# MoE expert stage: turning the hidden activations on VectorE in 32×32 blocks, with the column order of the gate/up products and the related semaphores rearranged to match

A Trainium2 kernel in raw Bass, reviewed for correctness before it was run.

## The reference

~~~python
import jax, jax.numpy as jnp
from jax import lax
import numpy as np
D_MODEL = 1024
BATCH = 1
SEQ = 256
DEPTH = 2
DEC_BATCH = 8
DEC_SEQ = 1
PAST_LEN = 1024
PAGE_SIZE = 128
N_POOL_LAYERS = (DEPTH + 1) // 2
N_NSA_LAYERS = DEPTH // 2
POOL_WINDOWS = (2, 4, 8, 16)
N_POOL_GROUPS = len(POOL_WINDOWS)
POOL_GROUP = D_MODEL // N_POOL_GROUPS
POOL_BUF = max(POOL_WINDOWS) - 1
N_HEADS = 16
HEAD_DIM = D_MODEL // N_HEADS
N_KV_HEADS = 4
GQA = N_HEADS // N_KV_HEADS
CMP_BLOCK = 32
SLC_BLOCK = 64
SLC_TOPK = 16
WINDOW = 512
Q_BLOCK = 64
N_BRANCH = 3
KV_W = N_KV_HEADS * HEAD_DIM
Q_W = N_HEADS * HEAD_DIM
NSA_IN_COLS = Q_W + 6 * KV_W + N_BRANCH * N_HEADS
FORCE_BONUS = 1000.0
D_FF = 3584
N_EXPERTS = 8
TOP_K = 2
EPS = 1e-6
NEG = -1e30
kernel_name = 'pool_nsa_hybrid_decode_step'
def rmsnorm(x, g):
    xf = x.astype(jnp.float32)
    y = xf * lax.rsqrt(jnp.mean(xf * xf, axis=-1, keepdims=True) + EPS)
    return (y * g.astype(jnp.float32)).astype(x.dtype)
def alibi_slopes():
    h = jnp.arange(1, N_HEADS + 1, dtype=jnp.float32)
    return jnp.exp2(-8.0 * h / N_HEADS).reshape(N_KV_HEADS, GQA)
def masked_softmax(s, mask, axes):
    s = jnp.where(mask, s, NEG)
    m = jnp.max(s, axis=axes, keepdims=True)
    p = jnp.where(mask, jnp.exp(s - m), 0.0)
    return p / jnp.maximum(jnp.sum(p, axis=axes, keepdims=True), 1e-30)
def pool_mix(h, buf, w_pool, pool_scale):
    B, Q, D = h.shape
    P = buf.shape[1]
    full = jnp.concatenate([buf, h], axis=1)
    c = jnp.pad(jnp.cumsum(full.astype(jnp.float32), axis=1), ((0, 0), (1, 0), (0, 0)))
    end = P + 1 + jnp.arange(Q)
    c_end = c[:, end]
    parts = []
    for g, w in enumerate(POOL_WINDOWS):
        sl = slice(g * POOL_GROUP, (g + 1) * POOL_GROUP)
        start = jnp.maximum(end - w, 0)
        cnt = (end - start).astype(jnp.float32)[None, :, None]
        parts.append((c_end[..., sl] - c[:, start, sl]) / cnt)
    pooled = (jnp.concatenate(parts, axis=-1) - h.astype(jnp.float32)).astype(h.dtype)
    mixed = jnp.einsum('bqgc,gce->bqge', pooled.reshape(B, Q, N_POOL_GROUPS, POOL_GROUP), w_pool)
    y = mixed.reshape(B, Q, D) * pool_scale
    return y, full[:, -POOL_BUF:]
def nsa_project(h, w_in):
    B, L, _ = h.shape
    z = h @ w_in
    q = z[..., :Q_W].reshape(B, L, N_KV_HEADS, GQA, HEAD_DIM)
    kv = z[..., Q_W:Q_W + 6 * KV_W].reshape(B, L, 6, N_KV_HEADS, HEAD_DIM)
    gates = jax.nn.sigmoid(z[..., Q_W + 6 * KV_W:].astype(jnp.float32)).reshape(B, L, N_BRANCH, N_KV_HEADS, GQA)
    return q, kv, gates
def compress(x, w_cmp):
    B, L = x.shape[:2]
    nc = L // CMP_BLOCK
    xb = x[:, :nc * CMP_BLOCK].reshape(B, nc, CMP_BLOCK, N_KV_HEADS, HEAD_DIM)
    return jnp.einsum('bnckd,ck->bnkd', xb, w_cmp)
def to_slc_blocks(x):
    B, L = x.shape[:2]
    ns = -(-L // SLC_BLOCK)
    x = jnp.pad(x, ((0, 0), (0, ns * SLC_BLOCK - L), (0, 0), (0, 0)))
    return x.reshape(B, ns, SLC_BLOCK, N_KV_HEADS, HEAD_DIM).transpose(0, 3, 1, 2, 4)
def nsa_attend(q, gates, q_pos, kc, vc, ks, vs, kw, vw, w_pos):
    f32 = jnp.float32
    scale = HEAD_DIM ** -0.5
    slopes = alibi_slopes()
    tq = q_pos.astype(f32)
    B, Q = q.shape[:2]
    nc = kc.shape[1]
    c_idx = jnp.arange(nc)
    c_end = (c_idx + 1) * CMP_BLOCK - 1
    c_mid = c_idx.astype(f32) * CMP_BLOCK + (CMP_BLOCK - 1) / 2
    s_c = jnp.einsum('bqkgd,bckd->bkgqc', q, kc, preferred_element_type=f32) * scale \
        - slopes[:, :, None, None] * (tq[:, None] - c_mid[None, :])
    p_c = masked_softmax(s_c, c_end[None, :] <= q_pos[:, None], -1)
    o_c = jnp.einsum('bkgqc,bckd->bqkgd', p_c, vc)
    ns = ks.shape[2]
    r = SLC_BLOCK // CMP_BLOCK
    imp = jnp.pad(p_c.sum(axis=2), ((0, 0), (0, 0), (0, 0), (0, ns * r - nc)))
    imp = imp.reshape(B, N_KV_HEADS, Q, ns, r).sum(-1)
    blk = q_pos // SLC_BLOCK
    j = jnp.arange(ns)[None, :]
    valid = j <= blk[:, None]
    forced = (j == 0) | (j == blk[:, None]) | (j == blk[:, None] - 1)
    score = jnp.where(valid, imp + jnp.where(forced, FORCE_BONUS, 0.0), -1.0)
    _, idx = lax.top_k(score, min(SLC_TOPK, ns))
    gather = jax.vmap(jax.vmap(lambda blocks, ids: blocks[ids]))
    gk = gather(ks, idx)
    gv = gather(vs, idx)
    pos = idx[..., None] * SLC_BLOCK + jnp.arange(SLC_BLOCK)
    dist = (tq[:, None, None] - pos.astype(f32))[:, :, None]
    s_s = jnp.einsum('bqkgd,bkqnsd->bkgqns', q, gk, preferred_element_type=f32) * scale \
        - slopes[:, :, None, None, None] * dist
    mask_s = (pos <= q_pos[:, None, None])[:, :, None]
    p_s = masked_softmax(s_s, mask_s, (-2, -1))
    o_s = jnp.einsum('bkgqns,bkqnsd->bqkgd', p_s, gv)
    wp = w_pos[None, :]
    tp = q_pos[:, None]
    s_w = jnp.einsum('bqkgd,bwkd->bkgqw', q, kw, preferred_element_type=f32) * scale \
        - slopes[:, :, None, None] * (tq[:, None] - w_pos.astype(f32)[None, :])
    mask_w = (wp <= tp) & (tp - wp < WINDOW) & (wp >= 0)
    p_w = masked_softmax(s_w, mask_w, -1)
    o_w = jnp.einsum('bkgqw,bwkd->bqkgd', p_w, vw)
    o = gates[:, :, 0, :, :, None] * o_c + gates[:, :, 1, :, :, None] * o_s + gates[:, :, 2, :, :, None] * o_w
    return o.astype(q.dtype)
def nsa_prompt(h, w_in, w_cmp_k, w_cmp_v, w_o):
    B, L, _ = h.shape
    q, kv, gates = nsa_project(h, w_in)
    kc = compress(kv[:, :, 0], w_cmp_k)
    vc = compress(kv[:, :, 1], w_cmp_v)
    ks = to_slc_blocks(kv[:, :, 2])
    vs = to_slc_blocks(kv[:, :, 3])
    kwp = jnp.pad(kv[:, :, 4:6], ((0, 0), (WINDOW, 0), (0, 0), (0, 0), (0, 0)))
    nqb = L // Q_BLOCK
    qb = q.reshape(B, nqb, Q_BLOCK, N_KV_HEADS, GQA, HEAD_DIM).transpose(1, 0, 2, 3, 4, 5)
    gb = gates.reshape(B, nqb, Q_BLOCK, N_BRANCH, N_KV_HEADS, GQA).transpose(1, 0, 2, 3, 4, 5)
    def one_block(args):
        qi, gi, i = args
        t0 = i * Q_BLOCK
        q_pos = t0 + jnp.arange(Q_BLOCK)
        band = lax.dynamic_slice_in_dim(kwp, t0, WINDOW + Q_BLOCK, axis=1)
        w_pos = t0 - WINDOW + jnp.arange(WINDOW + Q_BLOCK)
        return nsa_attend(qi, gi, q_pos, kc, vc, ks, vs, band[:, :, 0], band[:, :, 1], w_pos)
    o = lax.map(one_block, (qb, gb, jnp.arange(nqb)))
    o = o.transpose(1, 0, 2, 3, 4, 5).reshape(B, L, Q_W)
    wb = min(WINDOW, L)
    return o @ w_o, kv[:, :, :4], kv[:, L - wb:, 4:6]
def nsa_sample(h, past, win_buf, w_in, w_cmp_k, w_cmp_v, w_o):
    B, Q, _ = h.shape
    q, kv, gates = nsa_project(h, w_in)
    P = past.shape[1]
    full = jnp.concatenate([past, kv[:, :, :4]], axis=1)
    kc = compress(full[:, :, 0], w_cmp_k)
    vc = compress(full[:, :, 1], w_cmp_v)
    ks = to_slc_blocks(full[:, :, 2])
    vs = to_slc_blocks(full[:, :, 3])
    wb = win_buf.shape[1]
    win = jnp.concatenate([win_buf, kv[:, :, 4:6]], axis=1)
    w_pos = P - wb + jnp.arange(wb + Q)
    q_pos = P + jnp.arange(Q)
    o = nsa_attend(q, gates, q_pos, kc, vc, ks, vs, win[:, :, 0], win[:, :, 1], w_pos)
    keep = min(WINDOW, wb + Q)
    return o.reshape(B, Q, Q_W) @ w_o, kv[:, :, :4], win[:, wb + Q - keep:]
def swiglu(h, wg, wu, wd):
    return (jax.nn.silu(h @ wg) * (h @ wu)) @ wd
def moe(h, w_router, wg, wu, wd):
    logits = (h @ w_router).astype(jnp.float32)
    top_v, top_i = lax.top_k(logits, TOP_K)
    wts = jax.nn.softmax(top_v, axis=-1)
    gate = jnp.sum(jax.nn.one_hot(top_i, N_EXPERTS, dtype=jnp.float32) * wts[..., None], axis=-2)
    acc = jnp.zeros(h.shape, jnp.float32)
    for e in range(N_EXPERTS):
        acc = acc + gate[..., e, None] * swiglu(h, wg[e], wu[e], wd[e])
    return acc.astype(h.dtype)
def setup_inputs(seed: int = 0) -> dict:
    key = jax.random.key(seed)
    k = jax.random.split(key, 24)
    f32 = jnp.float32
    n_pages = PAST_LEN // PAGE_SIZE
    n_used = DEC_BATCH * n_pages
    n_phys = n_used + n_used // 4
    win_buf = min(WINDOW, PAST_LEN)
    def nrm(kk, shape, s):
        return jax.random.normal(kk, shape, f32) * s
    page_table = jax.random.permutation(k[5], n_phys)[:n_used].astype(jnp.int32).reshape(DEC_BATCH, n_pages)
    return {
        'x_prompt': nrm(k[0], (BATCH, SEQ, D_MODEL), 1.0),
        'x_sample': nrm(k[1], (DEC_BATCH, DEC_SEQ, D_MODEL), 1.0),
        'state_pool': nrm(k[2], (N_POOL_LAYERS, DEC_BATCH, POOL_BUF, D_MODEL), 1.0),
        'cache_kv': nrm(k[3], (N_NSA_LAYERS, n_phys, PAGE_SIZE, 4, N_KV_HEADS, HEAD_DIM), 1.0),
        'state_win': nrm(k[4], (N_NSA_LAYERS, DEC_BATCH, win_buf, 2, N_KV_HEADS, HEAD_DIM), 1.0),
        'page_table': page_table,
        'norm_mix': 1.0 + nrm(k[6], (DEPTH, D_MODEL), 0.05),
        'w_pool': nrm(k[7], (N_POOL_LAYERS, N_POOL_GROUPS, POOL_GROUP, POOL_GROUP), POOL_GROUP ** -0.5),
        'pool_scale': 0.5 + nrm(k[8], (N_POOL_LAYERS, D_MODEL), 0.05),
        'w_nsa_in': nrm(k[9], (N_NSA_LAYERS, D_MODEL, NSA_IN_COLS), D_MODEL ** -0.5),
        'w_cmp_k': (1.0 + nrm(k[10], (N_NSA_LAYERS, CMP_BLOCK, N_KV_HEADS), 0.1)) / CMP_BLOCK,
        'w_cmp_v': (1.0 + nrm(k[11], (N_NSA_LAYERS, CMP_BLOCK, N_KV_HEADS), 0.1)) / CMP_BLOCK,
        'w_nsa_out': nrm(k[12], (N_NSA_LAYERS, Q_W, D_MODEL), Q_W ** -0.5),
        'norm_ffn': 1.0 + nrm(k[13], (DEPTH, D_MODEL), 0.05),
        'w_ffn_gate': nrm(k[14], (N_POOL_LAYERS, D_MODEL, D_FF), D_MODEL ** -0.5),
        'w_ffn_up': nrm(k[15], (N_POOL_LAYERS, D_MODEL, D_FF), D_MODEL ** -0.5),
        'w_ffn_down': nrm(k[16], (N_POOL_LAYERS, D_FF, D_MODEL), D_FF ** -0.5),
        'w_router': nrm(k[17], (N_NSA_LAYERS, D_MODEL, N_EXPERTS), D_MODEL ** -0.5),
        'w_moe_gate': nrm(k[18], (N_NSA_LAYERS, N_EXPERTS, D_MODEL, D_FF), D_MODEL ** -0.5),
        'w_moe_up': nrm(k[19], (N_NSA_LAYERS, N_EXPERTS, D_MODEL, D_FF), D_MODEL ** -0.5),
        'w_moe_down': nrm(k[20], (N_NSA_LAYERS, N_EXPERTS, D_FF, D_MODEL), D_FF ** -0.5),
        'norm_final': 1.0 + nrm(k[21], (D_MODEL,), 0.05),
    }
def reference(x_prompt, x_sample, state_pool, cache_kv, state_win, page_table,
              norm_mix, w_pool, pool_scale, w_nsa_in, w_cmp_k, w_cmp_v, w_nsa_out,
              norm_ffn, w_ffn_gate, w_ffn_up, w_ffn_down,
              w_router, w_moe_gate, w_moe_up, w_moe_down, norm_final):
    xp, xs = x_prompt, x_sample
    pool_p, pool_s, kv_p, kv_s, win_p, win_s = [], [], [], [], [], []
    for i in range(DEPTH):
        j = i // 2
        hp = rmsnorm(xp, norm_mix[i])
        hs = rmsnorm(xs, norm_mix[i])
        if i % 2 == 0:
            yp, sp = pool_mix(hp, hp[:, :0], w_pool[j], pool_scale[j])
            ys, ss = pool_mix(hs, state_pool[j], w_pool[j], pool_scale[j])
            pool_p.append(sp)
            pool_s.append(ss)
        else:
            yp, kp, wp = nsa_prompt(hp, w_nsa_in[j], w_cmp_k[j], w_cmp_v[j], w_nsa_out[j])
            past = cache_kv[j, page_table]
            past = past.reshape(page_table.shape[0], -1, 4, N_KV_HEADS, HEAD_DIM)
            ys, ksn, wsn = nsa_sample(hs, past, state_win[j], w_nsa_in[j], w_cmp_k[j], w_cmp_v[j], w_nsa_out[j])
            kv_p.append(kp)
            kv_s.append(ksn)
            win_p.append(wp)
            win_s.append(wsn)
        xp = xp + yp
        xs = xs + ys
        hp = rmsnorm(xp, norm_ffn[i])
        hs = rmsnorm(xs, norm_ffn[i])
        if i % 2 == 0:
            xp = xp + swiglu(hp, w_ffn_gate[j], w_ffn_up[j], w_ffn_down[j])
            xs = xs + swiglu(hs, w_ffn_gate[j], w_ffn_up[j], w_ffn_down[j])
        else:
            xp = xp + moe(hp, w_router[j], w_moe_gate[j], w_moe_up[j], w_moe_down[j])
            xs = xs + moe(hs, w_router[j], w_moe_gate[j], w_moe_up[j], w_moe_down[j])
    y_prompt = rmsnorm(xp, norm_final)
    y_sample = rmsnorm(xs, norm_final)
    return (y_prompt, y_sample, jnp.stack(pool_p), jnp.stack(pool_s), jnp.stack(kv_p), jnp.stack(kv_s), jnp.stack(win_p), jnp.stack(win_s))
_drawn_inputs = setup_inputs
def setup_inputs(seed=0):
    import zlib
    import numpy as np
    out = dict(_drawn_inputs(seed))
    spreads = {}
    factors = {'w_cmp_k': 8.0, 'w_cmp_v': 6.163}
    for name, (base, spread) in spreads.items():
        noise = np.random.default_rng([zlib.crc32(name.encode()), seed]).standard_normal(out[name].shape)
        drawn = base * np.exp(spread * noise) if base else spread * noise
        out[name] = __import__('jax').numpy.asarray(drawn.astype(out[name].dtype))
    for name, factor in factors.items():
        out[name] = (out[name] * factor).astype(out[name].dtype)
    return out
~~~

## The kernel before

This version passed the check below.

Parts that the change does not touch are left out, as marked.

~~~python
from contextlib import ExitStack
import numpy as np
import concourse.bass as bass
from concourse import mybir
F32 = mybir.dt.float32
I32 = mybir.dt.int32
U32 = mybir.dt.uint32
ALU = mybir.AluOpType
ACT = mybir.ActivationFunctionType
AX = mybir.AxisListType.X
P = 128
D = 1024
NC = D // P
TP = 256
TS = 8
T = TP + TS
EPS = 1e-6
NEG = -1e30
POOL_WINDOWS = (2, 4, 8, 16)
POOL_BUF = 15
NH, NKV, GQA, HD = 16, 4, 4, 64
KVW = NKV * HD
QW = NH * HD
PAST = 1024
PAGE = 128
NPAGE = PAST // PAGE
CMP = 32
NCMP_P = TP // CMP
NCMP_D = PAST // CMP
SLC = 64
NSLC_D = PAST // SLC
WIN = 512
FORCE = 1000.0
SCALE = HD ** -0.5
DFF = 3584
NE = 8
FG = 512
NG = DFF // FG
FS = FG // P
NSLOT = 7
TILE = NC * FG
TT = T // 3
CT = 32
NT = 3
BAND0 = P + POOL_BUF + 1
BAND = BAND0 + P + 2 * TS
CAP = NT * CT
ITEM_TILES = (3, 2, 3, 3, 2, 3, 3, 2)
LT = ITEM_TILES[-1]
OFFSETS = (0, 64, 128, 192, 256, 96, 160, 224)
NR = len(OFFSETS)
NTC = 3
MAXI = NE + 8
DENSE_TILES = 3 * NG
USES_BEFORE = 4
LOOP0 = NE - 1
GATE, UP, DOWN = range(3)
NK = 8
EXPERT_TILES = 3 * NK
PART_AT = (0, 2048)
PART_W = (512, 384)
PART_R = (4, 3)
HW = sum(PART_W)
SLOPES = np.exp2(-8.0 * np.arange(1, NH + 1, dtype=np.float32) / NH).astype(np.float32)
# ... lines 65 to 106 left out
def pool_band(w):
# ... lines 108 to 112 left out
    before[TS:] = np.repeat(np.eye(TS), POOL_BUF, axis=0) * np.tile(np.arange(POOL_BUF) >= POOL_BUF + 1 - w, TS)[:, None] / w
# ... lines 114 to 120 left out
class Steps:
    def __init__(self, eng, sem):
        self.eng, self.sem, self.n, self.per, self.it = eng, sem, 0, 0, None
    def __call__(self, ins):
        ins.then_inc(self.sem, 1)
        self.n += 1
    def settle(self):
        if self.it is None:
            self.eng.wait_ge(self.sem, self.n)
        else:
            self.eng.wait_ge(self.sem, self.it * self.per + self.n)
    def loop(self, it, per):
        self.it, self.per, self.start = it, per, self.n
# ... lines 134 to 140 left out
def build(nc, x_prompt, x_sample, state_pool, cache_kv, state_win, page_table, norm_mix, w_pool, pool_scale,
# ... lines 142 to 146 left out
    with ctx:
        def sb(name, shape, dt=F32):
            return ctx.enter_context(nc.sbuf_tensor(name, shape, dt))
        def sem(name):
            return ctx.enter_context(nc.semaphore(name))
# ... lines 152 to 156 left out
        cst = sb("cst", [P, n_const])
        def K(name, rows=P):
            a, n = cols[name]
            return cst[0:rows, a:a + n]
# ... lines 161 to 177 left out
        AR = 15800
        arena = sb("arena", [P, AR])
        banks = ctx.enter_context(nc.psum_tensor("banks", [P, 8, 512], F32))
# ... lines 181 to 209 left out
        KC_, VC_, KS_, VS_, KW_, VW_ = range(6)
# ... lines 211 to 222 left out
        KEY_SLOT = (5, 6, 0, 1, 2, 3)
        kpart = [ring[:, KEY_SLOT[p], :].rearrange("p (i c n) -> p i c n", i=4, c=4) for p in range(6)]
        VALUE_SLOT = (5, 6, 0, 1, 2, 3)
        VALUE_CHUNK = (0, 1, 2, 3, 8, 4, 9, 5, 10, 6, 11, 7)
# ... lines 227 to 232 left out
        KT = kt_f.rearrange("p (s i t) -> p s i t", s=2, i=4)
# ... lines 234 to 236 left out
        PR = kt_f.rearrange("p (s r t) -> p s r t", s=8, r=2)
        PT = [arena[:, at:at + 512] for at in (0, 512, 6 * T, 10 * T)]
        pc_turned = arena[:, 0:512]
        pst = pst_f.rearrange("p (s n r) -> p s n r", s=8, n=4)
        NEG_MAX, SUM, INV_SUM, WEIGHT = range(4)
# ... lines 242 to 260 left out
        Y_PAIRS = (0, 2, 4)
# ... lines 262 to 266 left out
        h_rows = nc.dram_tensor("h_rows", (T, D), F32).ap()
# ... lines 268 to 276 left out
        kv_in = [sem(f"kv_in{k}") for k in range(12)]
        stage_in = [sem(f"stage_in{i}") for i in range(3)]
        stored, rows_moved = sem("stored"), sem("rows_moved")
        g_in, rows_ready = sem("g_in"), sem("rows_ready")
        xt_ps, xt_act, xt_dve, tok_sums, tok_root, vec_ps, vec_sb, wkT_ps, wkT_sb, wb_ready = (
            sem(n) for n in ("xt_ps", "xt_act", "xt_dve", "tok_sums", "tok_root", "vec_ps", "vec_sb", "wkT_ps", "wkT_sb",
                             "wb_ready"))
        sq_ready, sq_added, ms_ready, rms_ready, h_ready = (sem(n) for n in (
            "sq_ready", "sq_added", "ms_ready", "rms_ready", "h_ready"))
        band_ready, pool_ps, pool_act, pool_dve, mixed, pool_added = (sem(n) for n in ("band_ready", "pool_ps", "pool_act", "pool_dve", "mixed", "pool_added"))
        gu_ps, silu_done, hid_done, down_ps, ffn_added = (sem(n) for n in (
            "gu_ps", "silu_done", "hid_done", "down_ps", "ffn_added"))
        proj_ps, gate_scaled, proj_dve, nat_ps, nat_act, nat_dve, gates_ps, gate_e, gates_ready = (sem(n) for n in (
            "proj_ps", "gate_scaled", "proj_dve", "nat_ps", "nat_act", "nat_dve", "gates_ps", "gate_e", "gates_ready"))
        qz_zero, qz_ready, cp_ready, vcp_ps, vcp_sb, rep_ps, vcz_ready, cs_ps, cs_in, cs_exp, cs_w = (
            sem(n) for n in ("qz_zero", "qz_ready", "cp_ready", "vcp_ps", "vcp_sb", "rep_ps", "vcz_ready", "cs_ps",
                             "cs_in", "cs_exp", "cs_w"))
        kt_ps, kt_act, kt_dve, sc_done, comp_ps, comp_read, picked_all, xc_ps, kc_act, kc_dve, kc_used = (sem(n) for n in (
            "kt_ps", "kt_act", "kt_dve", "sc_done", "comp_ps", "comp_read", "picked_all", "xc_ps", "kc_act", "kc_dve", "kc_used"))
        dec_max, dec_exp, imp_in, imp_ps, gd_ps, dec_sum, dec_scaled, cr_sb, vd_ps = (sem(n) for n in (
            "dec_max", "dec_exp", "imp_in", "imp_ps", "gd_ps", "dec_sum", "dec_scaled", "cr_sb", "vd_ps"))
        ps_ps, ps_in, ps_max, ps_exp, pw_ready, pt_ps, pt_sb, pv_done, o_sb = (sem(n) for n in (
            "ps_ps", "ps_in", "ps_max", "ps_exp", "pw_ready", "pt_ps", "pt_sb", "pv_done", "o_sb"))
        pdt_ps, pdt_sb, od_sb, wo_ps, wo_added = (sem(n) for n in ("pdt_ps", "pdt_sb", "od_sb", "wo_ps", "wo_added"))
        xn_ps, xn_act, xn_dve, lg_ps, top_gap, top_exp, sel_ready, pos_ps, table_ready = (sem(n) for n in (
            "xn_ps", "xn_act", "xn_dve", "lg_ps", "top_gap", "top_exp", "sel_ready", "pos_ps", "table_ready"))
        P_ready, G_ready, xe_ps, xe_sb, tile_used, mgu_ps, msilu, mhid, mt_ps, mt_sb = (sem(n) for n in (
            "P_ready", "G_ready", "xe_ps", "xe_sb", "tile_used", "mgu_ps", "msilu", "mhid", "mt_ps", "mt_sb"))
        gt_ps, gt_sb, yn_sb, so_ps, so_added, yt_ps, y_ready, y_stored = (sem(n) for n in (
            "gt_ps", "gt_sb", "yn_sb", "so_ps", "so_added", "yt_ps", "y_ready",
            "y_stored"))
        od_nat, odt_ps = sem("od_nat"), sem("odt_ps")
        xw_ready, rt_ps, xn_norm = sem("xw_ready"), sem("rt_ps"), sem("xn_norm")
        rows_sb, xg_in, xe_half = sem("rows_sb"), sem("xg_in"), sem("xe_half")
        ident_in = sem("ident_in")
        dve_steps, filled, wq_ready = sem("dve_steps"), sem("filled"), sem("wq_ready")
        KV_TILE0 = DENSE_TILES
        Q_TILE0 = KV_TILE0 + 3
        O_TILE0 = Q_TILE0 + 2
        assert O_TILE0 + 2 == USES_BEFORE * NSLOT
        N_PROJ = 21
        ROUNDS = 12
# ... lines 319 to 336 left out
        def expert_view(kind, k):
            if kind != DOWN:
                return ring_f[:, 4 * HW * k:4 * HW * (k + 1)]
            part, q = divmod(k, 4)
            n = PART_R[part] * D
            at = part * 4 * PART_R[0] * D + q * n
            return ring_f[:, at:at + n]
        def used(i, kind, k):
            return i * EXPERT_TILES + (kind * NK + k + 1)
        def tiles_before(i):
            if isinstance(i, int):
                return sum(ITEM_TILES[:i])
            return i * LT + (sum(ITEM_TILES[:LOOP0]) - LOOP0 * LT)
        def part_tiles_before(i):
            if isinstance(i, int):
                return 2 * sum(n - 1 for n in ITEM_TILES[:i])
            return i * (2 * (LT - 1)) + 2 * (sum(n - 1 for n in ITEM_TILES[:LOOP0]) - LOOP0 * (LT - 1))
        def moe_source(weights, kind, k):
            w = weights[kind]
            if kind != DOWN:
                return w.rearrange("(c p) f -> p c f", p=P)[:, k]
            part, q = divmod(k, 4)
            rows = w[PART_AT[part]:PART_AT[part] + 4 * PART_W[part]]
            return rows.rearrange("(q p r) n -> p q (r n)", q=4, r=PART_R[part])[:, q]
        def part_value(p):
            return 16 * (16 if p < 4 else 4)
        def chunk_value(k):
            return 16 * (TS if VALUE_CHUNK[k] < NPAGE else 1) + (part_value(k // 2) if k % 2 == 0 else 0)
        GCOL = QW + 6 * KVW
        w_in_v = w_nsa_in[0].rearrange("(c p) n -> p c n", p=P)
        block = ctx.enter_context(nc.Block())
        @block.sync
        def _(sp):
            sp.dma_start(cst[:, 0:2 * P], consts[:, 0:2 * P]).then_inc(ident_in, 16)
            sp.dma_start(x_nat, x_prompt[0].rearrange("(j p) d -> p j d", p=P)).then_inc(xin, 16)
            sp.dma_start(samp[0:TS, :], x_sample.rearrange("b q d -> (b q) d")).then_inc(xsin, 16)
# ... lines 373 to 395 left out
            def value_chunk(k):
# ... lines 397 to 404 left out
                else:
                    rows = slice(P * (c - NPAGE), P * (c - NPAGE + 1))
                    sp.dma_start(dst, state_win[0, :, rows, 1].rearrange("b p k d -> p b (k d)")).then_inc(kv_in[k], 16)
            def out_tile(n):
                t = O_TILE0 + n
# ... lines 410 to 469 left out
            def expert_tile(i, kind, k, weights):
                if kind == UP:
                    sp.wait_ge(tile_used, used(i, GATE, k))
                elif kind == DOWN:
                    sp.wait_ge(tile_used, used(i, UP, min(k + 1, NK - 1)))
                elif not isinstance(i, int) or i > 0:
                    sp.wait_ge(tile_used, (i - 1) * EXPERT_TILES + (DOWN * NK + k + 1))
                sp.dma_start(expert_view(kind, k), moe_source(weights, kind, k)).then_inc(tile_in[k], 16)
            def expert(i, weights):
# ... lines 479 to 515 left out
        def _(gp):
# ... lines 517 to 561 left out
            def fetch_rows(i, nt):
                gp.wait_ge(rows_sb, i + 1)
                gp.wait_ge(xe_ps, i + 1)
                gp.indirect_dma_start(out=xg[0:CT * nt, :], out_offset=None, in_=h_rows,
                                      in_offset=bass.IndirectOffsetOnAxis(ap=rows_of[0:CT * nt, 0:1], axis=0)
                                      ).then_inc(xg_in, 16)
            gp.wait_ge(stored, 16 * 10)
            for i in range(LOOP0):
                fetch_rows(i, ITEM_TILES[i + 1])
            gp.wait_ge(xg_in, 16 * LOOP0)
            gp.dma_start(g_final[0:TT, :], bc(norm_final, 0, TT)).then_inc(xg_in, 16)
        @block.tensor
        def _(pe):
# ... lines 575 to 588 left out
            for c in range(NC):
                for j in range(2):
                    tr(banks[:, c, j * P:(j + 1) * P], x_nat[:, j, c * P:(c + 1) * P], ident)
                tr(banks[:, c, TP:T], samp[0:TS, c * P:(c + 1) * P], ident[0:TS, 0:TS]).then_inc(xt_ps, 1)
            pe.wait_ge(vecs_in, 6 * 16)
            pe.wait_ge(xt_dve, 1)
            tr(banks[:, 0, 0:48], vec_rows[:, :], ident[0:48, 0:48]).then_inc(vec_ps, 1)
            pe.wait_ge(band_ready, 1)
            for c in (1, 2, 3, 4, 5, 6, 7, 0):
# ... lines 598 to 607 left out
            def pool_chunk(c):
                mm(banks[:, c, P:TP], x_nat[:, 1, c * P:(c + 1) * P], band[:, c // 2, BAND0:BAND0 + P],
                   start=False, stop=False, skip_group_check=True)
                mm(banks[:, c, TP:T + TS], samp[:, c * P:(c + 1) * P], band[:, c // 2, BAND0 + P:],
                   start=False, stop=True, skip_group_check=True).then_inc(pool_ps, 1)
            def mix(g):
                pe.wait_ge(wpool_in, 4 * 16)
# ... lines 615 to 997 left out
            def gather(nt):
                cap = CT * nt
                for c in range(NC):
                    if c == 4:
                        last.then_inc(xe_half, 1)
                    for j in range(NTC):
                        last = mm(banks[:, 4 + 3 * (c // 4), (c % 4) * cap:(c % 4 + 1) * cap],
                                  xn[0:TT, j, c * P:(c + 1) * P], Pm[0:TT, j, 0:cap], start=(j == 0), stop=(j == NTC - 1))
                last.then_inc(xe_ps, 1)
            def rows_of_next(i):
                pe.wait_ge(P_ready, i + 2)
                for j in range(NTC):
                    for t in range(LT):
                        for hf in range(2):
                            q = 2 * hf + t
                            last = mm(banks[CT * q:CT * (q + 1), 4, :], Pm[0:TT, j, CT * t:CT * (t + 1)],
                                      xn[0:TT, j, 512 * hf:512 * (hf + 1)], start=(j == 0), stop=(j == NTC - 1),
                                      skip_group_check=True)
                last.then_inc(xe_ps, 1)
            def turn_next(i):
                pe.wait_ge(rows_sb, i * 1 + 1)
                for b in range(4):
                    last = tr(banks[:, 5, P * b:P * (b + 1)], xg[:, P * b:P * (b + 1)], ident)
                last.then_inc(xe_ps, 1)
            def turn_rows(i, nt):
                cap = CT * nt
                pe.wait_ge(xg_in, i * 16 + 16)
                for c in range(NC):
                    last = tr(banks[:, 4 + c // 4, (c % 4) * cap:(c % 4 + 1) * cap],
                              xg[0:cap, c * P:(c + 1) * P], ident[0:cap, 0:cap])
                last.then_inc(xe_ps, 1)
            keep_clock(2, 4)
            pe.wait_ge(xn_act, 5)
            pe.wait_ge(xn_dve, 1)
            pe.wait_ge(P_ready, 1)
            gather(ITEM_TILES[0])
            mm(banks[:, 5, 0:P], ones, ident, start=True, stop=True).then_inc(so_ps, NC)
            def products(kind, c, t, w):
                for part in range(2):
                    for q in range(4):
                        at = PART_AT[part] + PART_W[part] * q
                        last = mm(banks[CT * q:CT * (q + 1), 2 * t + part, 0:PART_W[part]], xe[:, c, CT * t:CT * (t + 1)],
                                  w[:, at:at + PART_W[part]], start=(c == 0), stop=(c == NC - 1), skip_group_check=True)
                return last
            def turn_hidden(i, t):
                pe.wait_ge(mhid, tiles_before(i) + (t + 1))
                for part in range(2):
                    for r in range(PART_R[part]):
                        a = PART_W[0] * part
                        last = tr(banks[:, 2 * t + part, P * r:P * (r + 1)],
                                  msg[:, t, a + r:a + PART_W[part]:PART_R[part]], ident)
                last.then_inc(mt_ps, 1)
            def gate_stage(i, first, nt, before):
                if not first:
                    pe.wait_ge(mt_sb, tiles_before(i))
                for c in range(NC):
                    if first and c % 4 == 0:
                        pe.wait_ge(xe_sb, c // 4 + 1)
                    if c == 0 and not first:
                        pe.wait_ge(xe_sb, i * 2 + 2)
                    wait_expert_tile(pe, i, GATE, c)
                    for t in range(nt):
                        last = products(GATE, c, t, expert_view(GATE, c))
                        if c == NC - 1 and t < nt - 1:
                            last.then_inc(mgu_ps, 1)
                    last.then_inc(tile_used, 1)
                    if not first:
                        scatter(i - 1, before, c)
            def up_stage(i, first, nt, after):
                for c in range(NC):
                    wait_expert_tile(pe, i, UP, c)
                    for t in range(nt):
                        if c == 0:
                            pe.wait_ge(msilu, tiles_before(i) + (t + 1))
                        last = products(UP, c, t, expert_view(UP, c))
                        if c == NC - 1 and t < nt - 1:
                            last.then_inc(mgu_ps, 1)
                        if c == NC - 1 and t == 1 and nt == 3:
                            turn_hidden(i, 0)
                    last.then_inc(tile_used, 1)
                    if c == 2:
                        if not first:
                            pe.wait_ge(so_added, i * NC + NC)
                        pe.wait_ge(G_ready, i + 1)
                        if isinstance(i, int):
                            pe.wait_ge(P_ready, i + 2)
                            for j in range(NTC):
                                last = mm(banks[0:CT * after, 6, 400:401], Pm[0:TT, j, 0:CT * after],
                                          K("token", TT)[:, j:j + 1], start=(j == 0), stop=(j == NTC - 1))
                        for j in range(NTC):
                            last = mm(banks[0:CT * nt, 7, j * TT:(j + 1) * TT], Gm[0:TT, j, 0:CT * nt], ident[0:TT, 0:TT],
                                      start=True, stop=True)
                        last.then_inc(gt_ps, 1)
                    if c == 3 and not isinstance(i, int):
                        rows_of_next(i)
            def down_products(k, nt, places):
                part, q4 = divmod(k, 4)
                w = expert_view(DOWN, k).rearrange("p (r n) -> p r n", n=D)
                for r in range(PART_R[part]):
                    for n in range(4 * places[0], 4 * places[1]):
                        place, q = divmod(n, 4)
                        t, h = (q % 2, 2 * (q // 2) + place) if place < 2 else (2, (q + 2) % 4)
                        at = PART_W[0] * part + P * r + CT * q4
                        last = mm(banks[CT * q:CT * (q + 1), 6 + place // 2, 256 * (place % 2):256 * (place % 2 + 1)],
                                  mh[:, t, at:at + CT], w[:, r, 256 * h:256 * (h + 1)],
                                  start=(k == 0 and r == 0 and place != 1), stop=(k == NK - 1 and r == PART_R[1] - 1),
                                  skip_group_check=True)
                return last
            def down_stage(i, nt, after):
                for t in range(nt):
                    if t or nt == 2:
                        turn_hidden(i, t)
                if isinstance(i, int):
                    pe.wait_ge(rows_sb, i + 1)
                pe.wait_ge(gt_sb, i + 1 if isinstance(i, int) else i * 2 + (1 - LOOP0))
                pe.wait_ge(mt_sb, tiles_before(i) + 2)
                for k in range(NK):
                    wait_expert_tile(pe, i, DOWN, k)
                    if k == 0 and nt == 3:
                        down_products(k, nt, (0, 2))
                        pe.wait_ge(mt_sb, tiles_before(i) + 3)
                        last = down_products(k, nt, (2, 3))
                    else:
                        last = down_products(k, nt, (0, nt))
                    last.then_inc(tile_used, 1)
                    if k == 3 and isinstance(i, int):
                        turn_rows(i, after)
                    if k == 3 and not isinstance(i, int):
                        turn_next(i)
                    if not isinstance(i, int) and k < 6:
                        if k == 5:
                            pe.wait_ge(xe_sb, i * 2 + 4)
                        rows_of_x(k)
            def scatter(i, nt, c):
                if c == 0:
                    pe.wait_ge(gt_sb, i + 1 if isinstance(i, int) else i * 2 + (2 - LOOP0))
                    pe.wait_ge(yn_sb, i + 1 if isinstance(i, int) else i * 2 + (2 - LOOP0))
                if c >= 2:
                    pe.wait_ge(so_added, i * NC + (NC + c - 1))
                for q in range(4):
                    at = c * P + CT * q
                    last = mm(banks[CT * q:CT * (q + 1), 6 + c % 2, 0:T], ynat[0:CT * nt, at:at + CT], GT[0:CT * nt, :],
                              start=True, stop=True, skip_group_check=True)
                last.then_inc(so_ps, 1)
            def rows_of_x(w):
                j, hf = divmod(w, 2)
                for c in range(4):
                    mm(banks[0:TT, w, c * P:(c + 1) * P], xT[:, 4 * hf + c, j * TT:(j + 1) * TT], ident,
                       start=(c == 0), stop=(c == 3), skip_group_check=True)
            def item(i, first, nt, before, after):
                gate_stage(i, first, nt, before)
                up_stage(i, first, nt, after)
                down_stage(i, nt, after)
            for i in range(LOOP0):
                item(i, i == 0, ITEM_TILES[i], ITEM_TILES[i - 1], ITEM_TILES[i + 1])
            pe.wait_ge(table_ready, 1)
            count = pe.value_load(n_items[0:1, 0:1], min_val=NE, max_val=MAXI)
            with pe.Fori(LOOP0, count) as i:
                item(i, False, LT, NT, LT)
                keep_clock(1, 7)
                pe.wait_ge(gt_sb, i * 2 + (2 - LOOP0))
                pe.wait_ge(yn_sb, i * 2 + (1 - LOOP0))
            for j in range(NTC):
                mm(banks[0:TT, 2 * j, :], GT[0:64, j * TT:(j + 1) * TT], ynat[0:64, 0:512],
                   start=False, stop=True, skip_group_check=True).then_inc(yt_ps, 1)
                mm(banks[0:TT, 2 * j + 1, :], GT2[64:P, j * TT:(j + 1) * TT], ynat[64:P, 512:1024],
                   start=False, stop=True, skip_group_check=True).then_inc(yt_ps, 1)
        @block.scalar
        def _(act):
# ... lines 1167 to 1177 left out
            for j in range(3):
                R = slice(0, P if j < 2 else TS)
# ... lines 1180 to 1187 left out
            for c in range(5, NC):
                act.wait_ge(xt_ps, c + 1)
                nc.scalar.copy(xT[:, c], banks[:, c, 0:T]).then_inc(xt_act, 1)
            act.wait_ge(vec_sb, 1)
            for c in range(1, NC, 2):
# ... lines 1193 to 1205 left out
            for w in range(0, 9, 2):
                act.wait_ge(nat_ps, w + 1)
                j, quad = divmod(w, 3)
                dst = kvn[:, j, 512 * quad:512 * (quad + 1)] if j < 2 else kvs[0:TS, 512 * quad:512 * (quad + 1)]
                nc.scalar.copy(dst, banks[0:(P if j < 2 else TS), 4 + w % 4, :]).then_inc(nat_act, 1)
            act.wait_ge(gates_ps, 1)
            fn(gn[:, 0:2], banks[:, 5, 0:96].rearrange("p (j n) -> p j n", j=2), ACT.Exp, scale=-1.0)
# ... lines 1213 to 1220 left out
            for r in range(ROUNDS):
                for i in (0, 2):
                    act.wait_ge(kt_ps, 4 * r + i + 1)
                    if r >= 2:
                        act.wait_ge(sc_done, r - 1)
                    nc.scalar.copy(KT[:, r % 2, i], banks[:, 4 + i, :]).then_inc(kt_act, 1)
                if r == 0:
                    act.wait_ge(cs_ps, 1)
                    nc.scalar.copy(pc_turned, banks[:, 1, :]).then_inc(cr_sb, 1)
                if r == 2:
                    act.wait_ge(cs_in, 1)
# ... lines 1232 to 1238 left out
            act.wait_ge(pdt_ps, 1)
            nc.scalar.copy(pcT, banks[:, 7, 0:TP]).then_inc(pdt_sb, 1)
            act.wait_ge(pdt_ps, 2)
            nc.scalar.copy(vcn, banks[:, 6, :].rearrange("p (z n) -> p z n", z=2)).then_inc(pdt_sb, 1)
            act.wait_ge(pdt_ps, 3)
            nc.scalar.copy(PcT, banks[:, 3, 0:32]).then_inc(pdt_sb, 1)
            for q in range(2):
                act.wait_ge(pdt_ps, q + 4)
# ... lines 1247 to 1250 left out
            for p in range(18):
# ... lines 1252 to 1259 left out
                if p >= 2:
                    width = 2 * P * (p % 2 + 1)
                    for q in (2 * p - 4, 2 * p - 3):
                        act.wait_ge(pt_ps, q + 1)
                        if q >= 4:
                            act.wait_ge(pv_done, q - 3)
                        nc.scalar.copy(PT[q % 4][:, 0:width], banks[:, 2 + q % 2, 0:width]).then_inc(pt_sb, 1)
                if p == 3:
                    act.wait_ge(pdt_ps, 6)
                    nc.scalar.copy(PwT_f, banks[:, 7, :]).then_inc(pdt_sb, 1)
                if p == 5:
                    act.wait_ge(pdt_ps, 7)
                    nc.scalar.copy(PnT_f[0:TS, :], banks[0:TS, 7, 0:2 * P]).then_inc(pdt_sb, 1)
                if p == 14:
                    act.wait_ge(vd_ps, 13)
                    nc.scalar.copy(odn, banks[:, 6, :]).then_inc(od_nat, 1)
            def rows_out(hf, j):
                nc.scalar.copy(xn[0:TT, j, 512 * hf:512 * (hf + 1)], banks[0:TT, 1 + j, :]).then_inc(xn_act, 1)
            for c in range(NC):
                act.wait_ge(wo_added, c + 1)
# ... lines 1280 to 1291 left out
            def xe_copies(nt, first=False):
                cap = CT * nt
                for hf in range(2):
                    if first:
                        act.wait_ge(xe_ps if hf else xe_half, 1)
                    nc.scalar.copy(xe[:, 4 * hf:4 * hf + 4, 0:cap],
                                   banks[:, 4 + (3 if first else 1) * hf, 0:4 * cap].rearrange("p (c s) -> p c s", c=4)).then_inc(xe_sb, 1)
            xe_copies(ITEM_TILES[0], True)
            def item(i, nt, after):
                for t in range(nt):
                    if t < nt - 1:
                        act.wait_ge(mgu_ps, part_tiles_before(i) + (t + 1))
                    else:
                        act.wait_ge(tile_used, used(i, GATE, NK - 1))
                    for part in range(2):
                        a = PART_W[0] * part
                        last = fn(msg[:, t, a:a + PART_W[part]], banks[:, 2 * t + part, 0:PART_W[part]], ACT.Silu)
                    last.then_inc(msilu, 1)
                if not isinstance(i, int):
                    fn(y_rms[0:TT, 0:1], eps[0:TT, 0:1], ACT.Sqrt)
                if isinstance(i, int):
                    act.wait_ge(gt_ps, i + 1)
                    act.wait_ge(xg_in, i * 16)
                    nc.scalar.copy(rows_of[0:CT * after, :], banks[0:CT * after, 6, 400:401]).then_inc(rows_sb, 1)
                else:
                    act.wait_ge(xe_ps, i * 2 + (LOOP0 + 2 - 2 * LOOP0))
                    nc.scalar.copy(xg[:, 0:512], banks[:, 4, :]).then_inc(rows_sb, 1)
                for t in range(nt):
                    act.wait_ge(mt_ps, tiles_before(i) + (t + 1))
                    for part in range(2):
                        a = PART_W[0] * part
                        last = nc.scalar.copy(mh[:, t, a:a + PART_W[part]], banks[:, 2 * t + part, 0:PART_W[part]])
                    last.then_inc(mt_sb, 1)
                if isinstance(i, int):
                    act.wait_ge(xe_ps, i + 2)
                    xe_copies(after)
                else:
                    act.wait_ge(xe_ps, i * 2 + (LOOP0 + 3 - 2 * LOOP0))
                    turned = banks[:, 5, :].rearrange("p (c h s) -> p c h s", c=4, h=2)
                    for hf in range(2):
                        nc.scalar.copy(xe[:, 4 * hf:4 * hf + 4, 0:CT * LT], turned[:, :, hf]).then_inc(xe_sb, 1)
                act.wait_ge(tile_used, i * EXPERT_TILES + EXPERT_TILES)
                for hf in range(2):
                    if hf and not isinstance(i, int):
                        act.wait_ge(gt_sb, i * 2 + (2 - LOOP0))
                    last = nc.scalar.copy(ynat[0:64, 512 * hf:512 * (hf + 1)], banks[64 * hf:64 * (hf + 1), 6, :])
                    if hf == 0 and not isinstance(i, int):
                        last.then_inc(yn_sb, 1)
                if nt == 3:
                    for h in range(4):
                        q = (h + 2) % 4
                        last = nc.scalar.copy(ynat[64:96, 256 * h:256 * (h + 1)], banks[CT * q:CT * (q + 1), 7, 0:256])
                last.then_inc(yn_sb, 1)
            for i in range(LOOP0):
                item(i, ITEM_TILES[i], ITEM_TILES[i + 1])
            act.wait_ge(table_ready, 1)
            count = act.value_load(n_items[0:1, 0:1], min_val=NE, max_val=MAXI)
            with act.Fori(LOOP0, count) as i:
                item(i, LT, LT)
            for j in range(NTC):
# ... lines 1352 to 1358 left out
        def _(dve):
            V = nc.vector
# ... lines 1361 to 1374 left out
            def scale_band(j, c0, c1):
                R = slice(0, P if j < 2 else TS)
# ... lines 1377 to 1728 left out
            R = slice(0, TT)
# ... lines 1730 to 1776 left out
            def places(code, nt):
                cap = CT * nt
                for j in range(NTC):
                    last = ts(Pm[R, j, 0:cap], K("iota_s", TT)[:, 0:cap], posc[R, j, bass.ds(code, 1)], None, ALU.is_equal)
                last.then_inc(P_ready, 1)
            for j in range(NTC):
                last = ts(Pm[R, j, 0:CT * ITEM_TILES[0]], K("iota_s", TT)[:, 0:CT * ITEM_TILES[0]], posc[R, j, 0:1], rs3[R, j:j + 1],
                          ALU.is_equal, ALU.mult)
            last.then_inc(P_ready, 1)
            for r in range(NR):
                step(tt(gx[R, :, r], oh1[R], oh2[R], ALU.add))
# ... lines 1788 to 1828 left out
            def weighted_places(code, nt):
                cap = CT * nt
                for j in range(NTC):
                    last = ts(Gm[R, j, 0:cap], K("iota_s", TT)[:, 0:cap], posc[R, j, bass.ds(code, 1)],
                              gxc[R, j, bass.ds(code, 1)], ALU.is_equal, ALU.mult)
                last.then_inc(G_ready, 1)
            dve.wait_ge(xe_ps, 1)
            for j in range(NTC):
                ts(xn[R, j], xn[R, j], rs3[R, j:j + 1], None, ALU.mult).then_inc(xn_norm, 1)
            def scattered(i):
                for c in range(NC):
                    dve.wait_ge(so_ps, i * NC + (NC + c + 1))
                    tt(xT[:, c], banks[:, 6 + c % 2, 0:T], xT[:, c], ALU.add).then_inc(so_added, 1)
            def item(i, first, nt, after):
                if not first:
                    scattered(i - 1)
                weighted_places(code_of(i), nt)
                places(code_of(i + 1), after)
                dve.wait_ge(gt_ps, i + 1)
                if not isinstance(i, int):
                    V.memset(GT[CT * LT:CAP, :], 0.0)
                    V.tensor_copy(GT2[64:P, :], banks[0:64, 7, 0:T])
                V.tensor_copy(GT[0:CT * nt, :], banks[0:CT * nt, 7, 0:T]).then_inc(gt_sb, 1)
                for t in range(nt):
                    dve.wait_ge(msilu, tiles_before(i) + (t + 1))
                    if t < nt - 1:
                        dve.wait_ge(mgu_ps, part_tiles_before(i) + (nt + t))
                    else:
                        dve.wait_ge(tile_used, used(i, UP, NK - 1))
                    for part in range(2):
                        a = PART_W[0] * part
                        last = tt(msg[:, t, a:a + PART_W[part]], msg[:, t, a:a + PART_W[part]],
                                  banks[:, 2 * t + part, 0:PART_W[part]], ALU.mult)
                    last.then_inc(mhid, 1)
                if not isinstance(i, int):
                    dve.wait_ge(tile_used, i * EXPERT_TILES + EXPERT_TILES)
                    V.tensor_copy(ynat[64:P, 512:1024], banks[64:P, 6, :]).then_inc(gt_sb, 1)
            for i in range(LOOP0):
                item(i, i == 0, ITEM_TILES[i], ITEM_TILES[i + 1] if i + 1 < LOOP0 else LT)
            count = dve.value_load(n_items[0:1, 0:1], min_val=NE, max_val=MAXI)
            with dve.Fori(LOOP0, count) as i:
                item(i, False, LT, LT)
            dve.wait_ge(xg_in, 16 * (LOOP0 + 1))
            for j in range(NTC):
                dve.wait_ge(rms_ready, 4 + j)
                step(V.reciprocal(y_rstd[R, j:j + 1], y_rms[R, j:j + 1]))
# ... lines 1875 to 1877 left out
INPUTS = ["x_prompt", "x_sample", "state_pool", "cache_kv", "state_win", "page_table", "norm_mix", "w_pool",
          "pool_scale", "w_nsa_in", "w_cmp_k", "w_cmp_v", "w_nsa_out", "norm_ffn", "w_ffn_gate", "w_ffn_up",
          "w_ffn_down", "w_router", "w_moe_gate", "w_moe_up", "w_moe_down", "norm_final"]
OUTPUTS = [(1, TP, D), (TS, 1, D), (1, 1, POOL_BUF, D), (1, TS, POOL_BUF, D), (1, 1, TP, 4, NKV, HD),
           (1, TS, 1, 4, NKV, HD), (1, 1, TP, 2, NKV, HD), (1, TS, WIN, 2, NKV, HD)]
def kernel(**inputs):
# ... lines 1884 to 1887 left out
    for name in INPUTS:
        a = np.ascontiguousarray(inputs[name])
        arrays["in_" + name] = a
        args.append(nc.dram_tensor("in_" + name, a.shape, mybir.dt.from_np(a.dtype), kind="ExternalInput").ap())
    table = np.concatenate(list(constants().values()), axis=1)
    arrays["in_consts"] = table
    args.append(nc.dram_tensor("in_consts", table.shape, F32, kind="ExternalInput").ap())
    for i, shape in enumerate(OUTPUTS):
        args.append(nc.dram_tensor(f"out_{i}", shape, F32, kind="ExternalOutput").ap())
# ... lines 1897 to 1900 left out
~~~

## The change

The hidden activations of each expert tile have to be transposed before the down projection. The earlier version did this with TensorE transposes into PSUM and ScalarE copies back to SBUF. This version has the gate and up products read their weight columns in an order where VectorE's 32×32 block transpose, SBUF to SBUF, gives the stationary layout the down products need. TensorE and ScalarE are thereby relieved of that work, `mt_ps` goes away, `mhid` and `mt_sb` count one per part, and the loop's `rows_of_x` calls move to later down tiles.

~~~diff
--- before.py
+++ after.py
@@ -299,10 +299,10 @@
             "ps_ps", "ps_in", "ps_max", "ps_exp", "pw_ready", "pt_ps", "pt_sb", "pv_done", "o_sb"))
         pdt_ps, pdt_sb, od_sb, wo_ps, wo_added = (sem(n) for n in ("pdt_ps", "pdt_sb", "od_sb", "wo_ps", "wo_added"))
         xn_ps, xn_act, xn_dve, lg_ps, top_gap, top_exp, sel_ready, pos_ps, table_ready = (sem(n) for n in (
             "xn_ps", "xn_act", "xn_dve", "lg_ps", "top_gap", "top_exp", "sel_ready", "pos_ps", "table_ready"))
-        P_ready, G_ready, xe_ps, xe_sb, tile_used, mgu_ps, msilu, mhid, mt_ps, mt_sb = (sem(n) for n in (
-            "P_ready", "G_ready", "xe_ps", "xe_sb", "tile_used", "mgu_ps", "msilu", "mhid", "mt_ps", "mt_sb"))
+        P_ready, G_ready, xe_ps, xe_sb, tile_used, mgu_ps, msilu, mhid, mt_sb = (sem(n) for n in (
+            "P_ready", "G_ready", "xe_ps", "xe_sb", "tile_used", "mgu_ps", "msilu", "mhid", "mt_sb"))
         gt_ps, gt_sb, yn_sb, so_ps, so_added, yt_ps, y_ready, y_stored = (sem(n) for n in (
             "gt_ps", "gt_sb", "yn_sb", "so_ps", "so_added", "yt_ps", "y_ready",
             "y_stored"))
         od_nat, odt_ps = sem("od_nat"), sem("odt_ps")
@@ -350,15 +350,19 @@
         def part_tiles_before(i):
             if isinstance(i, int):
                 return 2 * sum(n - 1 for n in ITEM_TILES[:i])
             return i * (2 * (LT - 1)) + 2 * (sum(n - 1 for n in ITEM_TILES[:LOOP0]) - LOOP0 * (LT - 1))
+        def turned_before(i):
+            if isinstance(i, int):
+                return 2 * sum(ITEM_TILES[:i])
+            return i * (2 * LT) + 2 * (sum(ITEM_TILES[:LOOP0]) - LOOP0 * LT)
         def moe_source(weights, kind, k):
             w = weights[kind]
             if kind != DOWN:
                 return w.rearrange("(c p) f -> p c f", p=P)[:, k]
             part, q = divmod(k, 4)
             rows = w[PART_AT[part]:PART_AT[part] + 4 * PART_W[part]]
-            return rows.rearrange("(q p r) n -> p q (r n)", q=4, r=PART_R[part])[:, q]
+            return rows.rearrange("(j p r) n -> p j (r n)", j=4, r=PART_R[part])[:, q]
         def part_value(p):
             return 16 * (16 if p < 4 else 4)
         def chunk_value(k):
             return 16 * (TS if VALUE_CHUNK[k] < NPAGE else 1) + (part_value(k // 2) if k % 2 == 0 else 0)
@@ -1034,23 +1038,16 @@
             mm(banks[:, 5, 0:P], ones, ident, start=True, stop=True).then_inc(so_ps, NC)
             def products(kind, c, t, w):
                 for part in range(2):
                     for q in range(4):
-                        at = PART_AT[part] + PART_W[part] * q
+                        cols = w[:, PART_AT[part]:PART_AT[part] + 4 * PART_W[part]]
                         last = mm(banks[CT * q:CT * (q + 1), 2 * t + part, 0:PART_W[part]], xe[:, c, CT * t:CT * (t + 1)],
-                                  w[:, at:at + PART_W[part]], start=(c == 0), stop=(c == NC - 1), skip_group_check=True)
+                                  cols.rearrange("p (j s e) -> p s j e", j=4, s=4)[:, q], start=(c == 0), stop=(c == NC - 1),
+                                  skip_group_check=True)
                 return last
-            def turn_hidden(i, t):
-                pe.wait_ge(mhid, tiles_before(i) + (t + 1))
-                for part in range(2):
-                    for r in range(PART_R[part]):
-                        a = PART_W[0] * part
-                        last = tr(banks[:, 2 * t + part, P * r:P * (r + 1)],
-                                  msg[:, t, a + r:a + PART_W[part]:PART_R[part]], ident)
-                last.then_inc(mt_ps, 1)
             def gate_stage(i, first, nt, before):
                 if not first:
-                    pe.wait_ge(mt_sb, tiles_before(i))
+                    pe.wait_ge(mt_sb, turned_before(i))
                 for c in range(NC):
                     if first and c % 4 == 0:
                         pe.wait_ge(xe_sb, c // 4 + 1)
                     if c == 0 and not first:
@@ -1071,10 +1068,8 @@
                             pe.wait_ge(msilu, tiles_before(i) + (t + 1))
                         last = products(UP, c, t, expert_view(UP, c))
                         if c == NC - 1 and t < nt - 1:
                             last.then_inc(mgu_ps, 1)
-                        if c == NC - 1 and t == 1 and nt == 3:
-                            turn_hidden(i, 0)
                     last.then_inc(tile_used, 1)
                     if c == 2:
                         if not first:
                             pe.wait_ge(so_added, i * NC + NC)
@@ -1096,39 +1091,37 @@
                 for r in range(PART_R[part]):
                     for n in range(4 * places[0], 4 * places[1]):
                         place, q = divmod(n, 4)
                         t, h = (q % 2, 2 * (q // 2) + place) if place < 2 else (2, (q + 2) % 4)
-                        at = PART_W[0] * part + P * r + CT * q4
+                        at = PART_W[0] * part + CT * (PART_R[part] * q4 + r)
                         last = mm(banks[CT * q:CT * (q + 1), 6 + place // 2, 256 * (place % 2):256 * (place % 2 + 1)],
                                   mh[:, t, at:at + CT], w[:, r, 256 * h:256 * (h + 1)],
                                   start=(k == 0 and r == 0 and place != 1), stop=(k == NK - 1 and r == PART_R[1] - 1),
                                   skip_group_check=True)
                 return last
             def down_stage(i, nt, after):
-                for t in range(nt):
-                    if t or nt == 2:
-                        turn_hidden(i, t)
                 if isinstance(i, int):
                     pe.wait_ge(rows_sb, i + 1)
                 pe.wait_ge(gt_sb, i + 1 if isinstance(i, int) else i * 2 + (1 - LOOP0))
-                pe.wait_ge(mt_sb, tiles_before(i) + 2)
+                pe.wait_ge(mt_sb, turned_before(i) + 4)
                 for k in range(NK):
                     wait_expert_tile(pe, i, DOWN, k)
                     if k == 0 and nt == 3:
                         down_products(k, nt, (0, 2))
-                        pe.wait_ge(mt_sb, tiles_before(i) + 3)
+                        pe.wait_ge(mt_sb, turned_before(i) + 6)
                         last = down_products(k, nt, (2, 3))
                     else:
                         last = down_products(k, nt, (0, nt))
                     last.then_inc(tile_used, 1)
                     if k == 3 and isinstance(i, int):
                         turn_rows(i, after)
                     if k == 3 and not isinstance(i, int):
                         turn_next(i)
-                    if not isinstance(i, int) and k < 6:
-                        if k == 5:
-                            pe.wait_ge(xe_sb, i * 2 + 4)
-                        rows_of_x(k)
+                    if not isinstance(i, int) and 2 <= k < 6:
+                        for w in ((0, 1), (2,), (3,), (4, 5))[k - 2]:
+                            if w == 5:
+                                pe.wait_ge(xe_sb, i * 2 + 4)
+                            rows_of_x(w)
             def scatter(i, nt, c):
                 if c == 0:
                     pe.wait_ge(gt_sb, i + 1 if isinstance(i, int) else i * 2 + (2 - LOOP0))
                     pe.wait_ge(yn_sb, i + 1 if isinstance(i, int) else i * 2 + (2 - LOOP0))
@@ -1315,14 +1308,8 @@
                     nc.scalar.copy(rows_of[0:CT * after, :], banks[0:CT * after, 6, 400:401]).then_inc(rows_sb, 1)
                 else:
                     act.wait_ge(xe_ps, i * 2 + (LOOP0 + 2 - 2 * LOOP0))
                     nc.scalar.copy(xg[:, 0:512], banks[:, 4, :]).then_inc(rows_sb, 1)
-                for t in range(nt):
-                    act.wait_ge(mt_ps, tiles_before(i) + (t + 1))
-                    for part in range(2):
-                        a = PART_W[0] * part
-                        last = nc.scalar.copy(mh[:, t, a:a + PART_W[part]], banks[:, 2 * t + part, 0:PART_W[part]])
-                    last.then_inc(mt_sb, 1)
                 if isinstance(i, int):
                     act.wait_ge(xe_ps, i + 2)
                     xe_copies(after)
                 else:
@@ -1848,19 +1835,26 @@
                 if not isinstance(i, int):
                     V.memset(GT[CT * LT:CAP, :], 0.0)
                     V.tensor_copy(GT2[64:P, :], banks[0:64, 7, 0:T])
                 V.tensor_copy(GT[0:CT * nt, :], banks[0:CT * nt, 7, 0:T]).then_inc(gt_sb, 1)
+                def hidden(t, part):
+                    a, w = PART_W[0] * part, PART_W[part]
+                    tt(msg[:, t, a:a + w], msg[:, t, a:a + w], banks[:, 2 * t + part, 0:w], ALU.mult).then_inc(mhid, 1)
+                def turn(t, part, n):
+                    a, w = PART_W[0] * part, PART_W[part]
+                    dve.wait_ge(mhid, turned_before(i) + n)
+                    V.transpose(mh[:, t, a:a + w].rearrange("p (j r s) -> p j r s", j=4, s=CT),
+                                msg[:, t, a:a + w].rearrange("p (j f r) -> p j r f", j=4, f=CT)).then_inc(mt_sb, 1)
                 for t in range(nt):
                     dve.wait_ge(msilu, tiles_before(i) + (t + 1))
                     if t < nt - 1:
                         dve.wait_ge(mgu_ps, part_tiles_before(i) + (nt + t))
                     else:
                         dve.wait_ge(tile_used, used(i, UP, NK - 1))
-                    for part in range(2):
-                        a = PART_W[0] * part
-                        last = tt(msg[:, t, a:a + PART_W[part]], msg[:, t, a:a + PART_W[part]],
-                                  banks[:, 2 * t + part, 0:PART_W[part]], ALU.mult)
-                    last.then_inc(mhid, 1)
+                    hidden(t, 0)
+                    hidden(t, 1)
+                    turn(t, 0, 2 * t + 1)
+                    turn(t, 1, 2 * t + 2)
                 if not isinstance(i, int):
                     dve.wait_ge(tile_used, i * EXPERT_TILES + EXPERT_TILES)
                     V.tensor_copy(ynat[64:P, 512:1024], banks[64:P, 6, :]).then_inc(gt_sb, 1)
             for i in range(LOOP0):
~~~

## The check

The check is the build for the chip, then a run in the instruction-level simulator with its race detector on. The run must end, and the outputs must be finite and agree with the reference within bounds. The ways it can end:

A. it passes
B. a data race: two accesses to the same memory (SBUF, PSUM or DRAM) that nothing orders, a PSUM bank conflict among them
C. a semaphore race: a wait that different increments can meet, or an increment or clear that is not ordered with a wait and can change what the wait sees
D. deadlock or hang: instructions wait on each other for ever, whether the build finds the cycle, the simulator stops, or the run times out
E. NaN or inf turns up in an output or on the way
F. wrong values: finite, but they differ from the reference by more than the check allows
G. a read of memory that was never written or still holds another tile's data, or an access out of bounds
H. the build refuses the kernel: no space, an operand or instruction that the hardware rules do not allow, or a check of the builder such as low-precision accumulation
I. the chip stops the program with an error

## The review, before the run

**Layout.** With W = `PART_W[part]` and R = `PART_R[part]`, W = 128R, so W/4 = 32R.
- `cols.rearrange("p (j s e) -> p s j e", j=4, s=4)[:, q]` gives quadrant q the weight columns `AT + j*W + q*32R + e`. They are stored at free offset `j*32R + e`.
- `turn` splits e into `f*R + r` and streams (j, r, f), so each run of 32 is one block. After the block transpose, partition 32q+f at offset `(j*R + r)*32 + s` holds hidden row `AT + j*128R + (32q+f)*R + r`, slot s.
- `moe_source` puts row `j*128R + p*R + r` on partition p. `down_products` reads `CT * (PART_R[part] * q4 + r)` with q4 = j.
- These agree for R = 4 (W = 512, 16 blocks) and R = 3 (W = 384, 12 blocks). Each contraction sums the same rows as before, so numerics do not move.

**`mhid`.** VectorE increments it twice per tile. The waits are `turned_before(i) + 2t+1` and `+ 2t+2`, each matching the `hidden` that wrote the part being turned. The same-engine read after write on `msg` is therefore covered.

**`mt_sb`.** Two increments per tile, from VectorE only. PE waits for `+4` (tiles 0 and 1), then `+6` when nt is 3. For the loop, `turned_before` is 4i + 2·(19−14) = 4i + 10. At i = 7 that is 38 = 2·19, the unrolled total, and each trip adds 4.

**`msg` reuse.** ScalarE's next Silu waits on `mgu_ps` or `tile_used` from a gate stage that began with `pe.wait_ge(mt_sb, turned_before(i))`. All earlier turns are done by then.

**`mh` reuse.** VectorE overwrites `mh` only after an up-stage signal of item i. PE issues that after the down products of item i−1, in order.

**Banks 0–5.**
- `hidden` reads banks 2t and 2t+1 while PE writes other tiles' banks. The turn count implies those reads are finished.
- `turn_rows` writes banks 4 and 5 at k = 3, after the `+6` wait when nt is 3.
- In the loop, `rows_of_x` on banks 0–3 follows the `+4` wait.
- Bank 4 comes after `turn_next`'s `rows_sb` wait, and bank 5 after `xe_sb >= i*2 + 4`.
- Each w from 0 to 5 is still issued exactly once, in order.

**Ordering lost from ScalarE.** `mt_sb` used to carry ScalarE's progress to PE. What PE still needs is covered by `rows_sb`, `xe_sb`, `yn_sb` and `msilu`. ScalarE's `xe` writes still wait for `xe_ps`, which PE raises in the down stage, after the up products have read `xe`.

**Deadlock.** VectorE does the scatter adds, places and GT copy before `hidden`. PE's waits for `so_added`, `P_ready` and `G_ready` at c = 2 are met without any turn. The turns need only msilu and the up products, both of which precede the down stage. No cycle appears.

**Initialised data.** All four quadrants of both parts are written by the products, so the 128-partition transposes read only written bytes. PSUM outputs stay contiguous in one bank, with `start` set per quadrant at c = 0. `hidden` has one PSUM input.

**Least trust: the operand forms.**
- `V.transpose` is given fp32 views of shape [128, 4, R, 32], the input with innermost step R. The Trainium skill's "VectorE: DVE Perf Modes" says the engine transposes independent 32×32 blocks, which is the meaning used here. The builder must accept the four-dimensional view and the simulator must take blocks in stream order.
- The gate/up moving operand is now [128, 4, 32R] against a two-dimensional output. The element counts match, 512 or 384.
- Three free dimensions fit the four-pair operand encoding that "SBUF — State Buffer" describes.

The definitions of `msg` and `mh` are not shown. The old PSUM round trip would have tolerated an alias between them; the new path would not. Two separate names with different roles make an alias unlikely.

Chances: A 80, B 4, C 2, D 2, E 1, F 4, G 1, H 6, I 0.

Forecast: A

## The result

The version passed the check. It also gave the right result on a Trainium2 chip.

## Which parts matter

Each of these was run through the same check:

- the change without its part at lines 1118 to 1130 (from `pe.wait_ge(mt_sb, tiles_before(i) + 3)`) of the kernel before: failed with a data race ("RaceCondition: Single-core race (core 0) / READ(arena) without proper synchronization with prior op WRITE(arena) which is DVE instruction #602, but this READ is only synchronized with DVE instructions through #599. / Prior Instruction I-14393 : DVE StreamTranspose wait:S[mhid]>=5 out=[dt.float32@arena_set+10432:[[15800, 128], [1, 512]]] in=[dt.float32@arena_set+7744:[[15800, 128], [128, 4], [1, 4], [4, 32]]]  update:S[mt_sb]++1")

## Why

The hidden activations now go from `msg` to `mh` on VectorE. Three things must hold: the column order, the counts, and the reuse of the banks.

**Column order.** Take W = `PART_W[part]` and R = `PART_R[part]`, so W = 128R.
- `products` gives quadrant q the columns j·W + q·32R + e, stored at j·32R + e.
- `turn` splits e into f·R + r. After the block transpose, hidden row j·128R + (32q+f)·R + r sits on partition 32q+f at offset 32·(R·j + r) + slot.
- `moe_source` puts that same row on partition p = 32q+f, and `at = PART_W[0] * part + CT * (PART_R[part] * q4 + r)` reads it.

The old `P * r + CT * q4` would give offset 128 instead of 32 for q4 = 0, r = 1. That is still written memory, so by reading the code the result would be finite and wrong; this was not run.

**`mt_sb` at tile 2.** Each tile now adds two.
- For item 0 with three tiles, `pe.wait_ge(mt_sb, turned_before(i) + 4)` covers tiles 0 and 1, and `turned_before(i) + 6` covers tile 2.
- The run without lines 1118 to 1130 kept `tiles_before(i) + 3`. In item 0 that is 3, already met by the wait for 4, so PE could read tile 2 of `mh` before it was written.
- The message agrees. `S[mhid]>=5` equals 2t+1 for t = 2 with `turned_before(0)` = 0, so the writer is item 0's turn of tile 2, part 0. No other item waits for that value.
- PE was ordered only through #599. Counting back from #602 over the two `hidden` calls of tile 2, #599 is the fourth turn, which is exactly what the wait for 4 gives.

**`mhid`.** `hidden` adds one per part, and each `turn` waits for the part it reads. The Trainium skill's "VectorE: DVE Perf Modes" says the pipeline drain does not make a same-engine read after write safe, so a semaphore wait is the sound way to order them although both instructions are on VectorE. One other VectorE instruction stands between each `turn` and the `hidden` it reads, which that page reports was also enough in its measured cases; the change was not run without these waits.

**Loop counts.** For the loop `turned_before(i)` is 4i + 10. At i = 7 it is 38, twice the 19 unrolled tiles, and each two-tile trip adds 4. A wrong constant would release PE early or leave it waiting.

**Reuse.**
- VectorE rewrites `mh` only after an up-stage signal of the current item. PE issues that after the previous item's down products.
- PE's down stage has already waited for every turn of its item, so the gate stage's `mt_sb` wait repeats a count already reached. It is safe but carries no new ordering.
- In the loop, banks 0 to 3 are free once `+4` is met. Bank 4 follows `turn_next`, and bank 5 follows `xe_sb >= i * 2 + 4`.

**Operand forms and storage.** The message prints a built `StreamTranspose` with input `[128, 4], [1, 4], [4, 32]` at 7744 and output at 10432. For this tile and part, source and target are disjoint ranges of `arena`. The gap, 2688, is three tiles of 896 columns, which suits two adjacent three-tile buffers.

**Not settled.** The part left out also held the new schedule of `rows_of_x`. The reported race concerns only the `mh` read. By reading, the old schedule also had its banks free, so the move looks like a matter of timing, but it was not run alone. No speed is shown.

## On a chip

A simulator pass alone leaves open whether the chip walks the four-dimensional transpose view in the same 32×32 block order and whether the semaphore counts hold under its real timing. The result states that this version also gave the right result on a Trainium2 chip, which answers this for the run made there; nothing shown covers other inputs, repeated runs or speed.

## The review in hindsight

The forecast was right. Two steps decided it. The layout was carried through as an index identity from `products` through `turn` to `down_products`. The `mt_sb` counts were also worked out: "PE waits for `+4` (tiles 0 and 1), then `+6` when nt is 3." The run with that part left out failed on the memory that the second wait guards.

The loop constant was checked against the unrolled total, 38 = 2·19, which is a place where an affine count can go wrong.

The place given least trust was the operand forms, and the possible alias of `msg` and `mh` was left open because their definitions are in omitted lines. That was fair. The tool message later showed the transpose being built and the two ranges apart for tile 2, part 0.

No real flaw stands out. The argument on `msg` reuse leans on the gate stage's `mt_sb` wait, though PE's down stage had already waited for the same count; the conclusion is the same either way.

## What to carry to other kernels

When a semaphore's increments per tile change, recompute every wait on it. A stale smaller count may already be met by an earlier wait on the same engine and then orders nothing, as the run with `tiles_before(i) + 3` showed. When a full transpose is replaced by VectorE's 32×32 block transpose, write the index of one element from producer to consumer and check it for each part width. Check that a VectorE instruction that reads what earlier ones wrote has a semaphore wait or an explicit drain for it; being on one engine is no substitute.
